# Expert 0's gate and up weights loaded early and split during the output-projection loop, with the weight-slot buffers rearranged

A Trainium2 kernel in raw Bass, reviewed for correctness before it was run.

## The reference

~~~python
import math
import jax, jax.numpy as jnp
from jax import lax
import numpy as np
D_MODEL = 1024
BATCH = 1
SEQ = 1024
DEPTH = 1
DEC_BATCH = 8
DEC_SEQ = 1
PAST_LEN = 1024
PAGE_SIZE = 128
GLA_HEADS = 4
GLA_DK = D_MODEL // 16
GLA_DV = D_MODEL // 8
GLA_RANK = 16
GLA_TAU = 16.0
GLA_CHUNK = 16
DIFF_HEADS = 4
DIFF_HEAD_DIM = D_MODEL // 16
DIFF_V_DIM = 2 * DIFF_HEAD_DIM
Q_BLOCK = 128
GLA_QK = GLA_HEADS * GLA_DK
GLA_V = GLA_HEADS * GLA_DV
DIFF_QK = DIFF_HEADS * 2 * DIFF_HEAD_DIM
DIFF_V = DIFF_HEADS * DIFF_V_DIM
D_IN = 2 * GLA_QK + 2 * GLA_V + GLA_RANK + 2 * DIFF_QK + DIFF_V
D_MIX = GLA_V + DIFF_V
N_GROUPS = 4
EXPERTS_PER_GROUP = 4
N_EXPERTS = N_GROUPS * EXPERTS_PER_GROUP
EXPERT_FF = D_MODEL // 4
TOP_K_IN_GROUP = 2
EPS = 1e-6
kernel_name = 'hymba_gla_diffattn_hier_moe_step'
def rmsnorm(x, g):
    xf = x.astype(jnp.float32)
    y = xf * lax.rsqrt(jnp.mean(xf * xf, axis=-1, keepdims=True) + EPS)
    return (y * g.astype(jnp.float32)).astype(x.dtype)
def project_heads(h, w_in, w_a2, b_a):
    B, L, _ = h.shape
    z = h @ w_in
    sizes = (GLA_QK, GLA_QK, GLA_V, GLA_V, GLA_RANK, DIFF_QK, DIFF_QK, DIFF_V)
    idx = [int(i) for i in np.cumsum(sizes)[:-1]]
    gq, gk, gv, gr, g_lr, dq, dk, dv = jnp.split(z, idx, axis=-1)
    log_a = jax.nn.log_sigmoid((g_lr @ w_a2 + b_a).astype(jnp.float32)) / GLA_TAU
    return (gq.reshape(B, L, GLA_HEADS, GLA_DK), gk.reshape(B, L, GLA_HEADS, GLA_DK),
            gv.reshape(B, L, GLA_HEADS, GLA_DV), gr,
            log_a.reshape(B, L, GLA_HEADS, GLA_DK),
            dq.reshape(B, L, DIFF_HEADS, 2 * DIFF_HEAD_DIM),
            dk.reshape(B, L, DIFF_HEADS, 2 * DIFF_HEAD_DIM),
            dv.reshape(B, L, DIFF_HEADS, DIFF_V_DIM))
def gla_chunked(q, k, v, log_a, s0):
    B, L, H, DK = q.shape
    DV = v.shape[-1]
    C = GLA_CHUNK
    pad = (-L) % C
    NC = (L + pad) // C
    def blocks(t):
        t = jnp.pad(t.astype(jnp.float32), ((0, 0), (0, pad), (0, 0), (0, 0)))
        return t.reshape(B, NC, C, H, t.shape[-1]).transpose(0, 3, 1, 2, 4)
    qc = blocks(q) * (GLA_DK ** -0.5)
    kc = blocks(k)
    vc = blocks(v)
    bc = jnp.cumsum(blocks(log_a), axis=3)
    causal = jnp.tril(jnp.ones((C, C), dtype=bool))[:, :, None]
    rel = bc[..., :, None, :] - bc[..., None, :, :]
    decay = jnp.where(causal, jnp.exp(jnp.where(causal, rel, 0.0)), 0.0)
    scores = jnp.einsum('bhnid,bhnjd,bhnijd->bhnij', qc, kc, decay)
    o_intra = jnp.einsum('bhnij,bhnjv->bhniv', scores, vc)
    b_last = bc[..., -1:, :]
    u = jnp.einsum('bhncd,bhncv->nbhdv', kc * jnp.exp(b_last - bc), vc)
    a_chunk = jnp.exp(b_last[..., 0, :]).transpose(2, 0, 1, 3)
    def step(s, inp):
        a, uu = inp
        return a[..., None] * s + uu, s
    s_final, s_start = lax.scan(step, s0.astype(jnp.float32), (a_chunk, u))
    o_inter = jnp.einsum('bhncd,nbhdv->bhncv', qc * jnp.exp(bc), s_start)
    o = (o_intra + o_inter).transpose(0, 2, 3, 1, 4).reshape(B, NC * C, H, DV)[:, :L]
    return o.astype(v.dtype), s_final.astype(s0.dtype)
def diff_attend(q, k, v, lam, q_pos, k_pos):
    q1, q2 = jnp.split(q, 2, axis=-1)
    k1, k2 = jnp.split(k, 2, axis=-1)
    mask = k_pos[None, :] <= q_pos[:, None]
    scale = DIFF_HEAD_DIM ** -0.5
    def probs(qa, ka):
        s = jnp.einsum('bqhd,bkhd->bhqk', qa, ka).astype(jnp.float32) * scale
        return jax.nn.softmax(jnp.where(mask, s, -jnp.inf), axis=-1)
    w = probs(q1, k1) - lam * probs(q2, k2)
    return jnp.einsum('bhqk,bkhv->bqhv', w.astype(v.dtype), v)
def diff_attn_prompt(q, k, v, lam):
    B, L, H, E = q.shape
    nb = L // Q_BLOCK
    qb = q.reshape(B, nb, Q_BLOCK, H, E).transpose(1, 0, 2, 3, 4)
    k_pos = jnp.arange(L)
    def one(args):
        i, qi = args
        return diff_attend(qi, k, v, lam, i * Q_BLOCK + jnp.arange(Q_BLOCK), k_pos)
    o = lax.map(one, (jnp.arange(nb), qb))
    return o.transpose(1, 0, 2, 3, 4).reshape(B, L, H, -1)
def hier_moe(h, w_rg, b_rg, w_re, b_re, w_gate, w_up, w_down):
    B, L, D = h.shape
    t = h.reshape(B * L, D)
    lg = (t @ w_rg).astype(jnp.float32) + b_rg
    pg = jax.nn.softmax(lg, axis=-1)
    g = jnp.argmax(lg, axis=-1)
    p_top = jnp.take_along_axis(pg, g[:, None], axis=-1)
    le_all = jnp.einsum('td,gde->tge', t, w_re)
    le = jnp.take_along_axis(le_all, g[:, None, None], axis=1)[:, 0].astype(jnp.float32) + b_re[g]
    top_v, top_i = lax.top_k(le, TOP_K_IN_GROUP)
    w2 = jax.nn.softmax(top_v, axis=-1) * p_top
    ids = g[:, None] * EXPERTS_PER_GROUP + top_i
    gates = jnp.sum(jax.nn.one_hot(ids, N_EXPERTS, dtype=jnp.float32) * w2[..., None], axis=1)
    hid = jax.nn.silu(jnp.einsum('td,edf->tef', t, w_gate)) * jnp.einsum('td,edf->tef', t, w_up)
    hid = hid * gates[..., None].astype(hid.dtype)
    out = jnp.einsum('tef,efd->td', hid, w_down)
    return out.reshape(B, L, D)
def hybrid_layer(x, p, lam, lam_init, s0, past_k, past_v):
    (norm1, w_in, w_a2, b_a, gla_g, diff_g, w_out, norm2,
     w_rg, b_rg, w_re, b_re, w_gate, w_up, w_down) = p
    B, L, _ = x.shape
    h = rmsnorm(x, norm1)
    gq, gk, gv, gr, log_a, dq, dk, dv = project_heads(h, w_in, w_a2, b_a)
    gla_o, s_new = gla_chunked(gq, gk, gv, log_a, s0)
    gla_o = rmsnorm(gla_o, gla_g) * jax.nn.silu(gr).reshape(B, L, GLA_HEADS, GLA_DV)
    if past_k is None:
        diff_o = diff_attn_prompt(dq, dk, dv, lam)
    else:
        past_len = past_k.shape[1]
        keys = jnp.concatenate([past_k, dk], axis=1)
        vals = jnp.concatenate([past_v, dv], axis=1)
        diff_o = diff_attend(dq, keys, vals, lam, past_len + jnp.arange(L), jnp.arange(past_len + L))
    diff_o = rmsnorm(diff_o, diff_g) * (1.0 - lam_init)
    mix = jnp.concatenate([gla_o.reshape(B, L, GLA_V), diff_o.reshape(B, L, DIFF_V)], axis=-1)
    x = x + mix @ w_out
    x = x + hier_moe(rmsnorm(x, norm2), w_rg, b_rg, w_re, b_re, w_gate, w_up, w_down)
    return x, dk, dv, s_new
def setup_inputs(seed: int = 0) -> dict:
    key = jax.random.key(seed)
    ks = jax.random.split(key, 32)
    n_pages = PAST_LEN // PAGE_SIZE
    n_used = DEC_BATCH * n_pages
    n_pool = n_used + max(1, n_used // 4)
    def nrm(k, shape, scale):
        return jax.random.normal(k, shape, jnp.float32) * scale
    return {
        'x_prompt': nrm(ks[0], (BATCH, SEQ, D_MODEL), 1.0),
        'x_sample': nrm(ks[1], (DEC_BATCH, DEC_SEQ, D_MODEL), 1.0),
        'cache_k': nrm(ks[2], (DEPTH, n_pool, PAGE_SIZE, DIFF_HEADS, 2 * DIFF_HEAD_DIM), 1.0),
        'cache_v': nrm(ks[3], (DEPTH, n_pool, PAGE_SIZE, DIFF_HEADS, DIFF_V_DIM), 1.0),
        'state_gla': nrm(ks[4], (DEPTH, DEC_BATCH, GLA_HEADS, GLA_DK, GLA_DV), 1.0),
        'page_table': jax.random.permutation(ks[5], n_pool)[:n_used].reshape(DEC_BATCH, n_pages).astype(jnp.int32),
        'norm1_g': 1.0 + nrm(ks[6], (DEPTH, D_MODEL), 0.05),
        'w_in': nrm(ks[7], (DEPTH, D_MODEL, D_IN), D_MODEL ** -0.5),
        'w_a2': nrm(ks[8], (DEPTH, GLA_RANK, GLA_QK), GLA_RANK ** -0.5),
        'b_a': nrm(ks[9], (DEPTH, GLA_QK), 0.1),
        'gla_norm_g': 1.0 + nrm(ks[10], (DEPTH, GLA_DV), 0.05),
        'lambda_q1': nrm(ks[11], (DEPTH, DIFF_HEAD_DIM), 0.1),
        'lambda_k1': nrm(ks[12], (DEPTH, DIFF_HEAD_DIM), 0.1),
        'lambda_q2': nrm(ks[13], (DEPTH, DIFF_HEAD_DIM), 0.1),
        'lambda_k2': nrm(ks[14], (DEPTH, DIFF_HEAD_DIM), 0.1),
        'diff_norm_g': 1.0 + nrm(ks[15], (DEPTH, DIFF_V_DIM), 0.05),
        'w_out': nrm(ks[16], (DEPTH, D_MIX, D_MODEL), D_MIX ** -0.5),
        'norm2_g': 1.0 + nrm(ks[17], (DEPTH, D_MODEL), 0.05),
        'w_router_g': nrm(ks[18], (DEPTH, D_MODEL, N_GROUPS), D_MODEL ** -0.5),
        'b_router_g': nrm(ks[19], (DEPTH, N_GROUPS), 0.01),
        'w_router_e': nrm(ks[20], (DEPTH, N_GROUPS, D_MODEL, EXPERTS_PER_GROUP), D_MODEL ** -0.5),
        'b_router_e': nrm(ks[21], (DEPTH, N_GROUPS, EXPERTS_PER_GROUP), 0.01),
        'w_gate': nrm(ks[22], (DEPTH, N_EXPERTS, D_MODEL, EXPERT_FF), D_MODEL ** -0.5),
        'w_up': nrm(ks[23], (DEPTH, N_EXPERTS, D_MODEL, EXPERT_FF), D_MODEL ** -0.5),
        'w_down': nrm(ks[24], (DEPTH, N_EXPERTS, EXPERT_FF, D_MODEL), EXPERT_FF ** -0.5),
        'norm_f_g': 1.0 + nrm(ks[25], (D_MODEL,), 0.05),
    }
def reference(x_prompt, x_sample, cache_k, cache_v, state_gla, page_table,
              norm1_g, w_in, w_a2, b_a, gla_norm_g, lambda_q1, lambda_k1, lambda_q2, lambda_k2,
              diff_norm_g, w_out, norm2_g, w_router_g, b_router_g, w_router_e, b_router_e,
              w_gate, w_up, w_down, norm_f_g):
    dec_b, n_pages = page_table.shape
    page = cache_k.shape[2]
    past_len = n_pages * page
    xp, xs = x_prompt, x_sample
    kp_l, vp_l, sp_l, ks_l, vs_l, ss_l = [], [], [], [], [], []
    for l in range(DEPTH):
        lam_init = 0.8 - 0.6 * math.exp(-0.3 * l)
        lam = (jnp.exp(jnp.sum((lambda_q1[l] * lambda_k1[l]).astype(jnp.float32)))
               - jnp.exp(jnp.sum((lambda_q2[l] * lambda_k2[l]).astype(jnp.float32))) + lam_init)
        p = (norm1_g[l], w_in[l], w_a2[l], b_a[l], gla_norm_g[l], diff_norm_g[l], w_out[l], norm2_g[l],
             w_router_g[l], b_router_g[l], w_router_e[l], b_router_e[l], w_gate[l], w_up[l], w_down[l])
        s0 = jnp.zeros((xp.shape[0], GLA_HEADS, GLA_DK, GLA_DV), xp.dtype)
        xp, kp, vp, sp = hybrid_layer(xp, p, lam, lam_init, s0, None, None)
        past_k = cache_k[l, page_table].reshape(dec_b, past_len, DIFF_HEADS, 2 * DIFF_HEAD_DIM)
        past_v = cache_v[l, page_table].reshape(dec_b, past_len, DIFF_HEADS, DIFF_V_DIM)
        xs, ks_, vs_, ss = hybrid_layer(xs, p, lam, lam_init, state_gla[l], past_k, past_v)
        kp_l.append(kp); vp_l.append(vp); sp_l.append(sp)
        ks_l.append(ks_); vs_l.append(vs_); ss_l.append(ss)
    y_prompt = rmsnorm(xp, norm_f_g)
    y_sample = rmsnorm(xs, norm_f_g)
    k_prompt = jnp.stack(kp_l, axis=0)
    v_prompt = jnp.stack(vp_l, axis=0)
    gla_prompt = jnp.stack(sp_l, axis=0)
    k_sample = jnp.stack(ks_l, axis=0)
    v_sample = jnp.stack(vs_l, axis=0)
    gla_sample = jnp.stack(ss_l, axis=0)
    return (y_prompt, y_sample, k_prompt, v_prompt, gla_prompt, k_sample, v_sample, gla_sample)
_drawn_inputs = setup_inputs
def setup_inputs(seed=0):
    import zlib
    import numpy as np
    out = dict(_drawn_inputs(seed))
    spreads = {}
    factors = {'b_router_g': 4.384, 'b_router_e': 5.61}
    for name, (base, spread) in spreads.items():
        noise = np.random.default_rng([zlib.crc32(name.encode()), seed]).standard_normal(out[name].shape)
        drawn = base * np.exp(spread * noise) if base else spread * noise
        out[name] = __import__('jax').numpy.asarray(drawn.astype(out[name].dtype))
    for name, factor in factors.items():
        out[name] = (out[name] * factor).astype(out[name].dtype)
    return out
~~~

## The kernel before

This version passed the check below.

Parts that the change does not touch are left out, as marked.

~~~python
import math
from contextlib import ExitStack
import concourse.bass as bass
from concourse import mybir
F32 = mybir.dt.float32
F16 = mybir.dt.float16
I32 = mybir.dt.int32
ALU = mybir.AluOpType
ACT = mybir.ActivationFunctionType
AX = mybir.AxisListType.X
P = 128
D = 1024
KC = D // P
SEQ = 1024
NB = 8
T = SEQ + NB
NT = SEQ // P
H = 4
DK, DV = 64, 128
RANK = 16
PAST = 1024
PAGE = 128
NPG = PAST // PAGE
CH = 344
NG, EPG, NE = 4, 4, 16
FF = 256
FIXED = 3
CAP_TOP, CAP_STEP = 212, 12
CAPS = [208] * FIXED + [max(P, CAP_TOP - CAP_STEP * j) for j in range(NE - FIXED)]
CAP = max(CAPS)
MORE = 80
FULL = FIXED + 1
SCL = 2.0 ** -14
SKIP = 1 << 20
NOV = 16
COLS = 2 * NE
SC = 64.0
ISC2 = 1.0 / (SC * SC)
EPS = 1e-6
TAU = 16.0
LAM_INIT = 0.8 - 0.6 * math.exp(-0.3 * 0)
NEG = -1e30
BIG = 60000.0
DQ, GQK, CODE, GV, GR, DKG, DVG = range(7)
GROUPS = [("T", 1552, 512), ("T", 0, 512), ("T", 1536, RANK), ("N", 512, 512), ("N", 1024, 512),
          ("T", 2064, 512), ("N", 2576, 512)]
HALVES = []
# ... lines 48 to 50 left out
HALVES_TO = [max(i for i, h in enumerate(HALVES) if h[0] <= g) + 1 for g in range(len(GROUPS))]
# ... lines 52 to 65 left out
UNITS = proj_units()
UNIT_AT = {u: i for i, u in enumerate(UNITS)}
UNITS_TO = [sum(1 for u in UNITS if u[0] <= g) for g in range(len(GROUPS))]
DEC = {n: i + 1 for i, n in enumerate(("max", "exp_in", "sums", "masked", "new_in", "out1", "out2", "weights",
                                       "normed"))}
DEC_AT = 4
KCH = 4 * NB
VQ = 2 * NPG
VQ_ONE = 4
OV_ROUTE = 14
OV_ACT = {n: i + 1 for i, n in enumerate(("weights_hi", "tokens_hi", "exp", "log", "sigmoid", "hidden_hi", "y"))}
OV_VEC = {n: i + 1 for i, n in enumerate(("weights_lo", "tokens_lo", "silu", "hidden", "hidden_lo", "y"))}
OV_PE = {n: i + 1 for i, n in enumerate(("tokens", "gate_up", "down"))}
MIXED = NT + 1
N_PAR = 3 + 1 + 4 + 1 + NG + 3
FIRST = 3
X_SEM = [(0, 1), (1, 1), (2, 1), (3, 2), (3, 2), (4, 2), (4, 2), (5, 2), (5, 2)]
GR_BANKS = 2
PB = 4
# ... lines 85 to 102 left out
BANK, NTH = unit_banks()
def build(nc, I, O):
    ctx = ExitStack()
    with ctx:
        def sb(name, shape, dt=F32):
            return ctx.enter_context(nc.sbuf_tensor(name, shape, dt))
        def sem(name):
            return ctx.enter_context(nc.semaphore(name))
        ps = ctx.enter_context(nc.psum_tensor("ps", [P, 8, 512], F32))
# ... lines 112 to 223 left out
        sexp = sb("sexp", [1, NE], I32)
        iof = sb("iof", [P, P])
        tokid = sb("tokid", [P, 9])
        strict16 = sb("strict16", [P, P], F16)
        ones16 = sb("ones16", [P, P], F16)
        mst = [w_reg[:, 6144 * i:6144 * (i + 1)] for i in range(2)]
        gate = [kv[:, t // 4, 512 * (t % 4):512 * (t % 4) + 512] if t < NT else junk[:, 512:1024]
                for t in range(NT + 1)]
        f16 = lambda ap: ap.bitcast(F16)
        gu = [[mix_reg[:, 0:1024], mix_reg[:, 1024:2048], mix_reg[:, 2048:3072], mix_reg[:, 3072:4096],
               mix_reg[:, 4096:5120], mix_reg[:, 5120:6144]],
              [mix_reg[:, 6144:7168], mix_reg[:, 7168:8192], dg_reg[:, 9216:10240], dg_reg[:, 10240:11264],
               dg_reg[:, 11264:12288], gs_reg[:, 0:1024]]]
        egh, egl, euh, eul = [[f16(gu[i][j]).rearrange("p (k f) -> p k f", k=KC) for i in range(2)]
                              for j in range(4)]
        edh, edl = [[f16(gu[i][j]).rearrange("p (k f) -> p k f", k=2) for i in range(2)] for j in (4, 5)]
        xg = hT_reg[:, 0:4096].bitcast(F16).rearrange("p (s g c) -> p s g c", s=2, g=2)
        xT = hT_reg[:, 4096:4096 + 2 * KC * CAP].bitcast(F16).rearrange("p (s l k t) -> p s l k t", s=2, l=2, k=KC)
        yb = kv
        eg = junk[:, 0:2 * CAP]
        hid = junk[:, 2 * CAP:4 * CAP]
        hidh = gt[:, 0, 0:2 * CAP].bitcast(F16).rearrange("p (s f t) -> p s f t", s=2, f=2)
# ... lines 246 to 382 left out
        qd = nc.dram_tensor("q_scratch", [NB, 512], F32, kind="Internal").ap()
        h2d = nc.dram_tensor("h2_scratch", [1 + T, 2 * D], F16, kind="Internal").ap()
        yd = nc.dram_tensor("y_scratch", [2 * T, D], F32, kind="Internal").ap()
# ... lines 386 to 389 left out
        UN = NT * H
        VBUF = [0 if k < VQ_ONE else (k - VQ_ONE + 1) % 3 for k in range(VQ)]
        VNTH = [VBUF[:k + 1].count(VBUF[k]) for k in range(VQ)]
        VBEFORE = [max([i for i in range(k) if VBUF[i] == VBUF[k]], default=-1) for k in range(VQ)]
        WO_AT = (3, 6, 9, 12)
# ... lines 395 to 403 left out
        REQ = [("d", i) for i in range(NT)] + [("x", t) for t in range(DEC_AT + 1)] + [("dec", 0)] \
# ... lines 405 to 456 left out
        def hidden_before(e):
            return e - 1 if one_bank(e) and one_bank(e - 1) else e
        def expert_parts(s, lo):
            dst = (egl, eul, edl) if lo else (egh, euh, edh)
            return [(dst[j][s], mst[s][:, 2048 * j:2048 * (j + 1)].rearrange("p (k f) -> p k f", k=2 if j == 2 else KC),
# ... lines 462 to 515 left out
        def _(sp):
            def load_x(t):
                sp.dma_start(xt(t), x_p[t] if t < NT else x_s).then_inc(s_x[X_SEM[t][0]], 16)
            def load_half(n):
                if n >= 2:
# ... lines 521 to 594 left out
            def load_wo(c):
                if c >= 2:
                    sp.wait_ge(s_wol, c - 1)
                else:
                    sp.wait_ge(s_wl, len(HALVES))
                sp.dma_start(stage[c % 2].rearrange("p (k n) -> p k n", k=2),
                             w_o[:, 2 * c:2 * c + 2]).then_inc(s_wo[c % 2], 16)
            for t in range(NT + 1):
                u = UNIT_AT[(DVG, t, 0)]
                sp.wait_ge(s_ev[BANK[u]], NTH[u])
                dst = O["v_prompt"][0, 0, t * P:(t + 1) * P].rearrange("p h e -> p (h e)") if t < NT \
                    else O["v_sample"][0, :, 0].rearrange("b h e -> b (h e)")
                sp.dma_start(dst, vd[0:rows(t), t]).then_inc(s_out, 16)
            for c in range(KC // 2):
                load_wo(c)
            sp.wait_ge(s_wTe, FILL0[UN])
            sp.wait_ge(s_pv, UN)
            for t in range(-2, NT + 1):
                if t + 2 <= NT:
                    if t >= 0:
                        sp.wait_ge(s_x1, 2 * (t + 1))
                    sp.dma_start(xr[0:rows(t + 2), t % 2], x_p[t + 2] if t + 2 < NT else x_s).then_inc(s_xr[t % 2], 16)
                if t >= 0:
                    sp.wait_ge(s_h2h, t + 1)
                    sp.wait_ge(s_h2l, t + 1)
                    sp.dma_start(h2d[1 + t * P:1 + t * P + rows(t)], h2s[0:rows(t), t % 2]).then_inc(s_h2o[t % 2], 16)
            sp.dma_start(h2d[0:1].rearrange("o (a b) -> (o a) b", a=16), zer16[0:16]).then_inc(s_h2o[1], 16)
            def expert(e):
                if e < FIXED:
                    return slice(e, e + 1)
                return bass.ds(sp.value_load(sexp[0:1, e:e + 1], min_val=0, max_val=NE - 1), 1)
            def load(w, sub, x, s, sems):
                src = I[w][0, x].rearrange("e (k p) f -> p (e k) f", p=P)
                sp.dma_start(mst[s][:, 2048 * sub:2048 * (sub + 1)].rearrange("p (k f) -> p k f", k=src.shape[1]),
                             src).then_inc(sems[s], 16)
            def load_gate_up(e):
                x = expert(e)
                load("w_gate", 0, x, e % 2, s_mw)
                load("w_up", 1, x, e % 2, s_mw)
            def load_down(e):
                load("w_down", 2, expert(e), e % 2, s_mwd)
            def slot(e):
                if e + 3 < NE:
                    sp.wait_ge(s_mlo, 2 * e + 4)
                    if e + 3 == FIXED:
                        sp.wait_ge(s_re, 4)
                    load_gate_up(e + 3)
                if e + 2 < NE:
                    sp.wait_ge(s_mld, e + 1)
                    load_down(e + 2)
            sp.wait_ge(s_om, 2 * (NT + 1))
            for e in range(2):
                load_gate_up(e)
                load_down(e)
            sp.wait_ge(s_mlo, 2)
            load_gate_up(2)
            for e in range(NE):
                slot(e)
            def overflow():
                with sp.Fori(0, NOV) as j:
                    sp.wait_ge(s_ovv, len(OV_VEC) * j + OV_ROUTE)
                    e = sp.value_load(oexp[0:1, bass.ds(j, 1)], min_val=0, max_val=NE - 1)
                    for i, w in enumerate((I["w_gate"], I["w_up"], I["w_down"])):
                        src = w[0, bass.ds(e, 1)].rearrange("e (k p) f -> p (e k) f", p=P)
                        sp.dma_start(mst[0][:, 2048 * i:2048 * (i + 1)].rearrange("p (k f) -> p k f", k=src.shape[1]),
                                     src).then_inc(s_ovw, 16)
                sp.wait_ge(s_ovy, 16 * NOV)
            when_overflow(sp, overflow)
# ... lines 663 to 665 left out
            for t in range(NT + 1):
                sp.wait_ge(s_fo, t + 1)
                dst = O["y_prompt"][0, t * P:(t + 1) * P] if t < NT else O["y_sample"].rearrange("b l d -> (b l) d")
                sp.dma_start(dst, fin[0:rows(t), t % 2]).then_inc(s_fout[t % 2], 16)
            sp.wait_ge(s_fout[0], 16 * 5)
            sp.wait_ge(s_fout[1], 16 * 4)
# ... lines 672 to 674 left out
        def _(pool):
# ... lines 676 to 746 left out
            link(pool.tensor_tensor(dod, dod, vout[:, 2], ALU.add))
            pool.tensor_tensor(dod, dod, vout[:, 3], ALU.add).then_inc(s_dcm, 1)
            for i in range(NT):
                power("d", i)
            for r in REQ[NT:REQ.index(("f", 0))]:
                power(*r)
            def split_first(done, s, part):
                dst, src, hi = expert_parts(s, 1)[part]
                pool.tensor_tensor(dst, src, hi, ALU.subtract).then_inc(done, 1)
            for part in range(2):
                pool.wait_ge(s_mh2, part + 1)
                split_first(s_mlo, 0, part)
            pool.wait_ge(s_mhd, 1)
            split_first(s_mld, 0, 2)
            def gather(e):
                if e >= 2:
                    pool.wait_ge(s_eT, 4 * (e - 1))
                for g, r in parts(e):
                    rows_at = bass.IndirectOffsetOnAxis(ap=tok[0:r, 2 * e + g:2 * e + g + 1], axis=0)
                    pool.indirect_dma_start(out=xg[0:r, e % 2, g, :], out_offset=None, in_=h2d[:, :],
                                            in_offset=rows_at, bounds_check=T, oob_is_err=False
                                            ).then_inc(s_gx[e % 2], 16)
            def scatter(e):
# ... lines 770 to 775 left out
            pool.wait_ge(s_rtr, NT + 2)
            pool.wait_ge(s_h2o[0], 16 * 5)
            pool.wait_ge(s_h2o[1], 16 * 4)
            gather(0)
            gather(1)
            for part in range(2):
                pool.wait_ge(s_mh2, part + 3)
                split_first(s_mlo, 1, part)
            pool.wait_ge(s_route, 1)
# ... lines 785 to 805 left out
        def _(act):
# ... lines 807 to 819 left out
            def split_w(n):
# ... lines 821 to 823 left out
                act.wait_ge(s_w[n % 2], 16 * (n // 2 + 1))
                act.activation(w_slot(slot_h, n), w_stage(n), ACT.Copy, scale=SC).then_inc(s_wh, 1)
            def split_group(g):
                for n in range(HALVES_TO[g - 1] if g else 0, HALVES_TO[g]):
                    split_w(n)
            def h_hi(t):
                r = rows(t)
                for b in range(2):
                    bank = 4 + 2 * (t % 2) + b
                    act.wait_ge(s_xT, t + 1)
                    act.activation(hTh[:, 4 * b:4 * b + 4, span(t)],
                                   ps[:, bank, 0:4 * r].rearrange("p (k t) -> p k t", k=4),
                                   ACT.Copy).then_inc(s_hh, 1)
            def read_proj(g, blk, j, out, in_, scale, **kw):
                u = UNIT_AT[(g, blk, j)]
                act.wait_ge(s_mm, u + 1)
                return act.activation(out, in_, ACT.Copy, scale=scale, **kw), u
            def read_hi(u):
                g, blk, j = UNITS[u]
                act.wait_ge(s_mm, u + 1)
                act.activation((qdh if g == DQ else kdh)[:, blk, CH * j:CH * (j + 1)], ps[:, BANK[u], 0:CH], ACT.Copy,
                               scale=SC * ISC2).then_inc(s_hi, 1)
            def plain_read(u):
                g, blk, j = UNITS[u]
                act.wait_ge(s_mm, u + 1)
                act.activation(*plain_target(g, blk, j), ACT.Copy,
                               scale=plain_scale(g, blk)).then_inc(s_ev[BANK[u]], 1)
            def plain_reads(g, first=0):
                for u, (gg, _, _) in enumerate(UNITS):
# ... lines 853 to 875 left out
            act.wait_ge(s_xn, NT + 1)
            act.activation(qn, ps[0:NB, 4, :], ACT.Copy, scale=1.0 / SC).then_inc(s_knr, 1)
            act.wait_ge(s_knr, 1)
            act.dma_start(qd, qn).then_inc(s_qd, 16)
# ... lines 880 to 886 left out
            act.wait_ge(s_dec, DEC["exp_in"])
            act.activation(dsc, dsc, ACT.Exp, scale=DK ** -0.5).then_inc(s_deca, 1)
            squares = [NT + 1]
            def out_square(r, t, h):
# ... lines 891 to 898 left out
            def gate_read(t):
# ... lines 900 to 907 left out
                act.activation(gt[0:r, t % 2], ps[0:r, BANK[u], :], ACT.Exp, scale=-ISC2)
                act.activation(gate[t][0:r], ps[0:r, BANK[u], :], ACT.Copy, scale=ISC2).then_inc(s_ev[BANK[u]], 1)
                act.wait_ge(s_ev[BANK[u]], NTH[u])
                link(act.activation(gt[0:r, t % 2], gt[0:r, t % 2], ACT.Ln, bias=1.0))
                act.activation(gt[0:r, t % 2], gt[0:r, t % 2], ACT.Exp, scale=-1.0).then_inc(s_ge, 1)
            for p in range(2):
                act.wait_ge(s_zr, 3 * p + 3)
# ... lines 915 to 920 left out
                for i, buf in enumerate((ea, ek, eb, ed)):
                    act.wait_ge(s_arg, 4 * p + i + 1)
                    act.activation(buf, buf, ACT.Exp, scale=1.0 / TAU).then_inc(s_exp, 1)
                    if i == 1:
                        gate_read(4 * p + 1)
                act.activation(es, bc, ACT.Exp, scale=1.0 / TAU).then_inc(s_exp, 1)
                gate_read(4 * p + 2)
                gate_read(4 * p + 3)
# ... lines 929 to 959 left out
            for t in range(NT + 1):
                r = rows(t)
                u = UNIT_AT[(DVG, t, 0)]
                if u % 2 == 0:
                    act.wait_ge(s_mm, u + 1)
                    act.activation(*plain_target(DVG, t, 0), ACT.Copy, scale=ISC2).then_inc(s_ev[BANK[u]], 1)
                act.wait_ge(s_kn, t + 2)
                if t >= 4:
                    act.wait_ge(s_kout[t % 4], 16 * (t // 4))
                act.activation(knat[0:r, t % 4], ps[0:r, 4 + (t + 1) % 2, :], ACT.Copy,
                               scale=1.0 / SC).then_inc(s_knr, 1)
                act.wait_ge(s_knr, t + 2)
                dst = O["k_prompt"][0, 0, t * P:(t + 1) * P].rearrange("p h e -> p (h e)") if t < NT \
                    else O["k_sample"][0, :, 0].rearrange("b h e -> b (h e)")
                act.dma_start(dst, knat[0:r, t % 4]).then_inc(s_kout[t % 4], 16)
            for i in range(4):
                act.wait_ge(s_kout[i], 16 * (NT // 4 + (i == 0)))
            def split_wo(c):
                act.wait_ge(s_wo[c % 2], 16 * (c // 2 + 1))
                act.activation(woh[:, 2 * c:2 * c + 2], stage[c % 2].rearrange("p (k n) -> p k n", k=2), ACT.Copy,
                               scale=SC).then_inc(s_woh, 1)
            for u in range(UN + 7):
                if u < UN:
                    i, h = u // H, u % H
                    n = (i + 1) * P
                    for m in range(2):
                        act.wait_ge(s_nm, 2 * u + m + 1)
                        if u >= 3 and m == 0:
                            act.wait_ge(s_wT, FILL0[u - 2])
                        act.activation(prob[:, u % 3, m, 0:n], scores(u, m), ACT.Exp, scale=DK ** -0.5 * ISC2,
                                       bias=mxn[:, u % 2, m:m + 1],
                                       accum_out=rsum[:, i % 3, h, m:m + 1]).then_inc(s_p, 1)
                if 2 <= u < UN + 2:
                    v = u - 2
                    i = v // H
                    for f in range(fills(v)):
                        w = min(4, i + 1 - 4 * f)
                        act.wait_ge(s_wT, FILL0[v] + f + 1)
                        if v >= 2 and f == 0:
                            act.wait_ge(s_pv, v - 1)
                        act.activation(wT[:, v % 2, 4 * f:4 * f + w], ps[:, 4 + (FILL0[v] + f) % 2, 0:P * w].rearrange(
                            "p (j q) -> p j q", j=w), ACT.Copy).then_inc(s_wTe, 1)
                if u in WO_AT:
                    split_wo(WO_AT.index(u))
                if u == 3:
                    act.wait_ge(s_dec, DEC["new_in"])
                    act.activation(dex, dex, ACT.Exp, scale=DK ** -0.5).then_inc(s_deca, 1)
                if u == 8:
                    act.wait_ge(s_vq, VQ)
# ... lines 1009 to 1011 left out
                if u % H == 3 and 7 <= u < UN + 7:
                    i = (u - 7) // H
                    act.wait_ge(s_pv, H * (i + 1))
                    for h in range(H):
                        if i or h:
                            act.wait_ge(s_dsq, H * i + h)
                        act.activation(junk[:, 0:DV], ps[:, 6 + i % 2, DV * h:DV * h + DV], ACT.Square,
                                       scale=rinv[:, i % 3, h, 0:1], accum_out=ss[:, 4 * i + h:4 * i + h + 1]
                                       ).then_inc(s_dsq, 1)
                if u % H == 2 and 10 <= u:
                    attn_hi_on(act, (u - 10) // H)
            for t in range(NT + 2):
                if t <= NT:
                    r = rows(t)
                    act.wait_ge(s_x1, 2 * (t + 1))
                    if t == DEC_AT + 1:
                        act.wait_ge(s_deca, 2 + H)
                    elif t:
                        act.wait_ge(s_x1q, t)
                    else:
                        act.wait_ge(s_dsq, UN)
                    act.activation(junk[0:r], x1[0:r, t], ACT.Square, accum_out=ss[0:r, t:t + 1]).then_inc(s_x1q, 1)
                    act.wait_ge(s_h2, t + 1)
                    if t >= 2:
                        act.wait_ge(s_h2o[t % 2], 16 * (t // 2))
                        act.wait_ge(s_h2T, t - 1)
                    act.activation(h2s[0:r, t % 2, 0:D], h2[0:r, t % 2], ACT.Copy).then_inc(s_h2h, 1)
                if t == DEC_AT:
                    act.wait_ge(s_dcm, 1)
# ... lines 1041 to 1056 left out
                    act.activation(h2T[:, v % 2, 0, :, 0:r], bank16(4)[:, 0:8 * r].rearrange("p (k t) -> p k t", k=KC),
                                   ACT.Copy)
                    act.activation(h2T[:, v % 2, 1, :, 0:r], bank16(5)[:, 0:8 * r].rearrange("p (k t) -> p k t", k=KC),
                                   ACT.Copy).then_inc(s_hTh, 1)
            act.wait_ge(s_h2, NT + 1)
            act.dma_start(gbc[:], I["norm_f_g"].partition_broadcast(P)).then_inc(s_g1, 16)
            for i in range(2):
                act.wait_ge(s_re, i + 1)
                act.activation(*((egx, eg4) if i == 0 else (dd, dd)), ACT.Exp).then_inc(s_rex, 1)
            def split_gate_up(e, j):
                act.wait_ge(s_mw[e % 2], 32 * (e // 2 + 1))
                dst, src, _ = expert_parts(e % 2, 0)[j]
                act.activation(dst, src, ACT.Copy, scale=SC).then_inc(s_mh2, 1)
            def split_down(s, loaded):
                act.wait_ge(s_mwd[s], loaded)
                dst, src, _ = expert_parts(s, 0)[2]
                act.activation(dst, src, ACT.Copy, scale=SC).then_inc(s_mhd, 1)
            def read_tokens(e, f):
                c = CAPS[e]
                act.wait_ge(s_eT, 4 * e + f + 1)
                act.activation(xT[:, e % 2, f // 2, 4 * (f % 2):4 * (f % 2) + 4, 0:c],
                               bank16(0)[:, 0:4 * c].rearrange("p (k t) -> p k t", k=4), ACT.Copy).then_inc(s_ea, 1)
            def slot(e):
                s = e % 2
                if e != NE:
                    c = CAPS[e]
                    g = eg[:, 0:2 * c]
                    act.wait_ge(s_gup, e + 1)
                    act.activation(g, gate_up(e)[0], ACT.Exp, scale=-ISC2).then_inc(s_sg, 1)
                    act.wait_ge(s_sg, 3 * e + 1)
                    act.activation(g, g, ACT.Ln, bias=1.0).then_inc(s_sg, 1)
                    act.wait_ge(s_sg, 3 * e + 2)
                    act.activation(g, g, ACT.Exp, scale=-1.0).then_inc(s_sg, 1)
                    if e != NE - 1:
                        read_tokens(e + 1, 0)
# ... lines 1092 to 1105 left out
                        ins = act.activation(yb[0:r, v % 2, D * g:D * g + 512], ps[0:r, 4 + 2 * g, :], ACT.Copy,
                                             scale=ISC2)
                    ins.then_inc(s_ya, 1)
                if e + 2 < NE:
                    split_gate_up(e + 2, 1)
                if e + 1 < NE:
                    if e != 0:
                        act.wait_ge(s_down, downs(e - 1))
                    split_down(1 - s, 16 * ((e + 1) // 2 + 1))
            for s, part, loaded, n, done in ((0, 0, s_mw, 32, s_mh2), (0, 1, s_mw, 32, s_mh2), (0, 2, s_mwd, 16, s_mhd),
                                             (1, 0, s_mw, 32, s_mh2), (1, 1, s_mw, 32, s_mh2)):
                act.wait_ge(loaded[s], n)
                dst, src, _ = expert_parts(s, 0)[part]
                act.activation(dst, src, ACT.Copy, scale=SC)
                act.activation(src, src, ACT.Copy, scale=SC).then_inc(done, 1)
            read_tokens(0, 0)
            read_tokens(0, 2)
            for e in range(NE + 1):
                slot(e)
            def overflow():
                with act.Fori(0, NOV) as j:
                    def v(n):
                        return len(OV_VEC) * j + (OV_ROUTE + OV_VEC[n])
                    def p(n):
# ... lines 1130 to 1138 left out
                    act.wait_ge(s_ovp, p("gate_up"))
                    act.activation(ove, ps[:, 2, 0:2 * P], ACT.Exp, scale=-ISC2).then_inc(s_ova, 1)
                    act.wait_ge(s_ova, a("exp"))
                    act.activation(ove, ove, ACT.Ln, bias=1.0).then_inc(s_ova, 1)
                    act.wait_ge(s_ova, a("log"))
                    act.activation(ove, ove, ACT.Exp, scale=-1.0).then_inc(s_ova, 1)
                    act.wait_ge(s_ovv, v("hidden"))
                    act.activation(ovhh, ovhid.rearrange("p (f t) -> p f t", f=2), ACT.Copy).then_inc(s_ova, 1)
                    act.wait_ge(s_ovp, p("down"))
                    act.activation(yb[:, 0, 0:512], ps[:, 4, :], ACT.Copy, scale=ISC2).then_inc(s_ova, 1)
            when_overflow(act, overflow)
            for t in range(NT + 1):
# ... lines 1151 to 1156 left out
        def _(dve):
# ... lines 1158 to 1243 left out
            for u in range(4, 12):
# ... lines 1245 to 1247 left out
                if u == 6:
                    dve.wait_ge(s_par, 16 * N_PAR)
                    dve.tensor_scalar(glag[:], glag[:], SC, None, ALU.mult).then_inc(s_glag, 1)
                    for i in range(2):
                        ins = dve.tensor_tensor_reduce(kv[:, 1, DK * i:DK * i + DK], lams[:, 2 * i], lams[:, 2 * i + 1],
# ... lines 1253 to 1410 left out
            def split_wo(c):
                dve.wait_ge(s_woh, c + 1)
                dve.scalar_tensor_tensor(wol[:, 2 * c:2 * c + 2], stage[c % 2].rearrange("p (k n) -> p k n", k=2), SC,
                                         woh[:, 2 * c:2 * c + 2], ALU.mult, ALU.subtract).then_inc(s_wol, 1)
            def normed(kind, t, n):
                pr, cr = rcol(kind, t)
# ... lines 1417 to 1485 left out
                        hs = slice(DV * h, DV * h + DV)
                        ins = dve.scalar_tensor_tensor(gt[:, i % 2, hs], ps[:, 6 + i % 2, hs], f[:, h:h + 1], dgain[:],
                                                       ALU.mult, ALU.mult)
                    ins.then_inc(s_dn, 1)
            dve.wait_ge(s_par, 16 * N_PAR)
            link(dve.tensor_scalar(wrh[:], wr[:], SC, None, ALU.mult))
            dve.scalar_tensor_tensor(wrl[:], wr[:], SC, wrh[:], ALU.mult, ALU.subtract).then_inc(s_wrs, 1)
            dve.wait_ge(s_g1, 32)
            link(dve.tensor_scalar(gbc[:], gbc[:], SC, None, ALU.mult))
            for t in range(NT + 3):
                if t <= NT:
                    r = rows(t)
                    dve.wait_ge(s_xr[t % 2], 16 * (t // 2 + 1))
                    for half in range(2):
                        cs = slice(512 * half, 512 * half + 512)
                        dve.wait_ge(s_om, 2 * t + half + 1)
                        dve.scalar_tensor_tensor(x1[0:r, t, cs], ps[0:r, 2 * (t % 2) + half, :], ISC2, xr[0:r, t % 2, cs],
                                                 ALU.mult, ALU.add).then_inc(s_x1, 1)
                    dve.wait_ge(s_x1q, t + 1)
                    normed("x", t, D)
                    dve.scalar_tensor_tensor(h2[0:r, t % 2], x1[0:r, t], rst[0:r, t:t + 1], gbc[0:r], ALU.mult,
                                             ALU.mult).then_inc(s_h2, 1)
                    if t >= 2:
                        dve.wait_ge(s_h2o[t % 2], 16 * (t // 2))
                        dve.wait_ge(s_h2T, t - 1)
                    dve.wait_ge(s_h2h, t + 1)
                    dve.tensor_tensor(h2s[0:r, t % 2, D:2 * D], h2[0:r, t % 2], h2s[0:r, t % 2, 0:D],
                                      ALU.subtract).then_inc(s_h2l, 1)
                if t == DEC_AT:
                    dve.wait_ge(s_deca, 2 + H)
# ... lines 1516 to 1613 left out
            link(dve.scalar_tensor_tensor(r_v, r_neg, -1.0, picked, ALU.mult, ALU.max))
            link(dve.tensor_scalar(r_none, picked, 0.0, float(SKIP), ALU.is_equal, ALU.mult))
            dve.tensor_scalar(r_neg, picked, 0.0, float(T), ALU.is_lt, ALU.mult)
            link(dve.tensor_tensor(r_v, r_v, r_none, ALU.add))
            dve.tensor_copy(tok[:, 2 * FULL:COLS], r_v[:, 2 * FULL:])
            dve.scalar_tensor_tensor(dest[:, 0:COLS], r_v, -1.0, r_neg, ALU.add, ALU.add)
            dve.wait_ge(s_rex, 2)
            link(dve.tensor_reduce(r_s, egx, AX, ALU.add))
            link(dve.reciprocal(r_pt, r_s))
            def split_gate_up(s, n):
                for j, (dst, src, hi) in enumerate(expert_parts(s, 1)[0:2]):
                    dve.wait_ge(s_mh2, n + (j + 1))
                    dve.scalar_tensor_tensor(dst, src, SC, hi, ALU.mult, ALU.subtract).then_inc(s_mlo, 1)
            def split_down(s, n):
                dve.wait_ge(s_mhd, n + 1)
                dst, src, hi = expert_parts(s, 1)[2]
                dve.scalar_tensor_tensor(dst, src, SC, hi, ALU.mult, ALU.subtract).then_inc(s_mld, 1)
            def read_tokens(e, f):
                c = CAPS[e]
                dve.wait_ge(s_eT, 4 * e + f + 1)
                dve.tensor_copy(xT[:, e % 2, f // 2, 4 * (f % 2):4 * (f % 2) + 4, 0:c],
                                bank16(1)[:, 0:4 * c].rearrange("p (k t) -> p k t", k=4)).then_inc(s_ev2, 1)
            def slot(e):
                s = e % 2
                if e != NE:
                    c = CAPS[e]
# ... lines 1640 to 1644 left out
                    dve.wait_ge(s_s1, e + 1)
                    dve.scalar_tensor_tensor(h, gate_up(e)[1], ISC2 * SC, g, ALU.mult, ALU.mult).then_inc(s_hf, 1)
                    if e != NE - 1:
                        read_tokens(e + 1, 3)
# ... lines 1649 to 1654 left out
                    if e >= 3:
                        dve.wait_ge(s_yo[v % 2], y_sent(e - 3))
                    for g, r in parts(v):
                        dve.wait_ge(s_down, downs(e - 2) + 2 * g + 2)
                        ins = dve.tensor_scalar(yb[0:r, v % 2, D * g + 512:D * g + D], ps[0:r, 5 + 2 * g, :], ISC2, None,
                                                ALU.mult)
                    ins.then_inc(s_yv, 1)
                if e == 0:
                    dve.wait_ge(s_mlo, 4)
                    dve.wait_ge(s_mld, 1)
                if e + 2 < NE:
                    split_gate_up(s, 2 * e + 4)
                if e + 1 < NE:
                    split_down(1 - s, e + 1)
            read_tokens(0, 1)
            read_tokens(0, 3)
            link(dve.tensor_scalar(r_s, dd, 1.0, None, ALU.add))
            link(dve.reciprocal(r_s, r_s))
            link(dve.tensor_tensor(gates[:, 0], r_s, r_pt, ALU.mult))
            dve.tensor_tensor(gates[:, 1], gates[:, 0], dd, ALU.mult)
            link(dve.scalar_tensor_tensor(r_oc, n_all, -float(CAP_TOP), r_capm, ALU.add, ALU.subtract))
            link(dve.tensor_tensor(r_cmp, r_oc.unsqueeze(2).to_broadcast([P, 16, 8]),
                                   r_thr.unsqueeze(1).to_broadcast([P, 16, 8]), ALU.is_gt))
# ... lines 1678 to 1692 left out
            def overflow():
                done = [0]
                def step(ins):
                    done[0] += 1
                    ins.then_inc(s_ovv, 1)
                    dve.wait_ge(s_ovv, done[0])
                dve.tensor_scalar(ov_iop, iof[:], SCL, None, ALU.mult)
                dve.tensor_scalar(ov_ioc, iof[:, 0:NOV], P * SCL, None, ALU.mult)
# ... lines 1701 to 1765 left out
        def _(pe):
# ... lines 1767 to 1808 left out
            def next_x(blk, j):
                t = FIRST + UNIT_AT[(DQ, blk, j)]
                if t <= NT:
                    x_transpose(t)
            def natural(n, t, hi, lo):
                r = rows(t)
                if n >= 2:
# ... lines 1816 to 1900 left out
            def sample_out():
# ... lines 1902 to 1907 left out
                ins.then_inc(s_ks, 1)
            def mix_transpose(n, t, src, ready, count):
                r = rows(t)
                pe.wait_ge(ready, count)
# ... lines 1912 to 1944 left out
            QUADS_AT = [(3,), (4,), (5, 6), (7,), (8, 9), (10,), (11, 12), (13,), (14, 15)]
# ... lines 1946 to 1955 left out
            def product(t):
                r = rows(t)
                pe.wait_ge(s_wol, KC // 2)
                pe.wait_ge(s_ml, MIXED + t + 1)
                pe.wait_ge(s_p, 2 * UN)
                if t >= 2:
                    pe.wait_ge(s_x1, 2 * (t - 1))
                for half in range(2):
                    cs = slice(512 * half, 512 * half + 512)
                    for k in range(KC):
                        ins = split_mm(ps[0:r, 2 * (t % 2) + half, :], mixh[:, k, span(t)], mixl[:, k, span(t)],
                                       woh[:, k, cs], wol[:, k, cs], k == 0, k == KC - 1)
                    ins.then_inc(s_om, 1)
            for u in range(len(UNITS) - PB, len(UNITS)):
                pe.wait_ge(s_ev[BANK[u]], NTH[u])
            pe.wait_ge(s_knr, NT + 2)
            for u in range(UN + 7):
# ... lines 1973 to 1998 left out
                if 2 <= u < UN + 2:
# ... lines 2000 to 2002 left out
                    for f in range(fills(v)):
                        k = FILL0[v] + f
                        if k >= 2:
                            pe.wait_ge(s_wTe, k - 1)
                        w = min(4, i + 1 - 4 * f)
                        for j in range(w):
# ... lines 2009 to 2011 left out
                if 3 <= u < UN + 3:
                    v = u - 3
                    i, h = v // H, v % H
                    pe.wait_ge(s_wTe, FILL0[v + 1])
                    if h == 0 and i == 1:
                        pe.wait_ge(s_dec, DEC["out2"])
                    if h == 0 and i >= 2:
                        pe.wait_ge(s_ml, MIXED + i - 1)
                    for j in range(i + 1):
                        ins = pe.matmul(ps[:, 6 + i % 2, DV * h:DV * h + DV], wT[:, v % 2, j], vd[:, j, DV * h:DV * h + DV],
                                        start=j == 0, stop=j == i)
                    ins.then_inc(s_pv, 1)
                if u in (1, 3):
                    m = u // 2
# ... lines 2026 to 2036 left out
            for t in range(NT + 3):
# ... lines 2038 to 2044 left out
                if 1 <= t <= NT + 1:
                    v = t - 1
                    r = rows(v)
                    pe.wait_ge(s_h2h, v + 1)
                    pe.wait_ge(s_h2l, v + 1)
                    if v:
                        pe.wait_ge(s_hTh, v)
                    else:
                        pe.wait_ge(s_wTe, FILL0[UN])
                    for lo in range(2):
                        for k in range(KC):
# ... lines 2056 to 2172 left out
_INS = ["x_prompt", "x_sample", "cache_k", "cache_v", "state_gla", "page_table", "norm1_g", "w_in", "w_a2", "b_a",
        "gla_norm_g", "lambda_q1", "lambda_k1", "lambda_q2", "lambda_k2", "diff_norm_g", "w_out", "norm2_g",
        "w_router_g", "b_router_g", "w_router_e", "b_router_e", "w_gate", "w_up", "w_down", "norm_f_g"]
_OUTS = [("y_prompt", (1, SEQ, D)), ("y_sample", (NB, 1, D)), ("k_prompt", (1, 1, SEQ, H, 2 * DK)),
         ("v_prompt", (1, 1, SEQ, H, DV)), ("gla_prompt", (1, 1, H, DK, DV)), ("k_sample", (1, NB, 1, H, 2 * DK)),
         ("v_sample", (1, NB, 1, H, DV)), ("gla_sample", (1, NB, H, DK, DV))]
def kernel(**inputs):
# ... lines 2180 to 2184 left out
    ins = {n: nc.dram_tensor("in_" + n, a.shape, mybir.dt.from_np(a.dtype), kind="ExternalInput").ap()
           for n, a in arrays.items()}
    outs = {n: nc.dram_tensor("out_" + n, shape, F32, kind="ExternalOutput").ap() for n, shape in _OUTS}
# ... lines 2188 to 2191 left out
~~~

## The change

The change hides the start of the expert phase behind the output projection. Expert 0's gate and up weights are fetched as soon as the `w_out` staging area has been consumed, and ACT and DVE split them into fp16 high and low parts between tiles of the x1/h2 loop. Slot 0's gate and up buffers move out of `mix_reg`, which the projection still reads, into `dg_reg` and `gs_reg`. Pool no longer splits expert 0: DVE does all three of its low parts, and Pool keeps only expert 1's gate and up.

~~~diff
--- before.py
+++ after.py
@@ -229,12 +229,11 @@
         mst = [w_reg[:, 6144 * i:6144 * (i + 1)] for i in range(2)]
         gate = [kv[:, t // 4, 512 * (t % 4):512 * (t % 4) + 512] if t < NT else junk[:, 512:1024]
                 for t in range(NT + 1)]
         f16 = lambda ap: ap.bitcast(F16)
-        gu = [[mix_reg[:, 0:1024], mix_reg[:, 1024:2048], mix_reg[:, 2048:3072], mix_reg[:, 3072:4096],
-               mix_reg[:, 4096:5120], mix_reg[:, 5120:6144]],
-              [mix_reg[:, 6144:7168], mix_reg[:, 7168:8192], dg_reg[:, 9216:10240], dg_reg[:, 10240:11264],
-               dg_reg[:, 11264:12288], gs_reg[:, 0:1024]]]
+        gu = [[dg_reg[:, 9216:10240], dg_reg[:, 10240:11264], dg_reg[:, 11264:12288], gs_reg[:, 0:1024],
+               mix_reg[:, 0:1024], mix_reg[:, 1024:2048]],
+              [mix_reg[:, 1024 * i:1024 * (i + 1)] for i in range(2, 8)]]
         egh, egl, euh, eul = [[f16(gu[i][j]).rearrange("p (k f) -> p k f", k=KC) for i in range(2)]
                               for j in range(4)]
         edh, edl = [[f16(gu[i][j]).rearrange("p (k f) -> p k f", k=2) for i in range(2)] for j in (4, 5)]
         xg = hT_reg[:, 0:4096].bitcast(F16).rearrange("p (s g c) -> p s g c", s=2, g=2)
@@ -606,20 +605,8 @@
                     else O["v_sample"][0, :, 0].rearrange("b h e -> b (h e)")
                 sp.dma_start(dst, vd[0:rows(t), t]).then_inc(s_out, 16)
             for c in range(KC // 2):
                 load_wo(c)
-            sp.wait_ge(s_wTe, FILL0[UN])
-            sp.wait_ge(s_pv, UN)
-            for t in range(-2, NT + 1):
-                if t + 2 <= NT:
-                    if t >= 0:
-                        sp.wait_ge(s_x1, 2 * (t + 1))
-                    sp.dma_start(xr[0:rows(t + 2), t % 2], x_p[t + 2] if t + 2 < NT else x_s).then_inc(s_xr[t % 2], 16)
-                if t >= 0:
-                    sp.wait_ge(s_h2h, t + 1)
-                    sp.wait_ge(s_h2l, t + 1)
-                    sp.dma_start(h2d[1 + t * P:1 + t * P + rows(t)], h2s[0:rows(t), t % 2]).then_inc(s_h2o[t % 2], 16)
-            sp.dma_start(h2d[0:1].rearrange("o (a b) -> (o a) b", a=16), zer16[0:16]).then_inc(s_h2o[1], 16)
             def expert(e):
                 if e < FIXED:
                     return slice(e, e + 1)
                 return bass.ds(sp.value_load(sexp[0:1, e:e + 1], min_val=0, max_val=NE - 1), 1)
@@ -632,8 +619,22 @@
                 load("w_gate", 0, x, e % 2, s_mw)
                 load("w_up", 1, x, e % 2, s_mw)
             def load_down(e):
                 load("w_down", 2, expert(e), e % 2, s_mwd)
+            sp.wait_ge(s_wol, KC // 2)
+            load_gate_up(0)
+            sp.wait_ge(s_wTe, FILL0[UN])
+            sp.wait_ge(s_pv, UN)
+            for t in range(-2, NT + 1):
+                if t + 2 <= NT:
+                    if t >= 0:
+                        sp.wait_ge(s_x1, 2 * (t + 1))
+                    sp.dma_start(xr[0:rows(t + 2), t % 2], x_p[t + 2] if t + 2 < NT else x_s).then_inc(s_xr[t % 2], 16)
+                if t >= 0:
+                    sp.wait_ge(s_h2h, t + 1)
+                    sp.wait_ge(s_h2l, t + 1)
+                    sp.dma_start(h2d[1 + t * P:1 + t * P + rows(t)], h2s[0:rows(t), t % 2]).then_inc(s_h2o[t % 2], 16)
+            sp.dma_start(h2d[0:1].rearrange("o (a b) -> (o a) b", a=16), zer16[0:16]).then_inc(s_h2o[1], 16)
             def slot(e):
                 if e + 3 < NE:
                     sp.wait_ge(s_mlo, 2 * e + 4)
                     if e + 3 == FIXED:
@@ -641,14 +642,14 @@
                     load_gate_up(e + 3)
                 if e + 2 < NE:
                     sp.wait_ge(s_mld, e + 1)
                     load_down(e + 2)
-            sp.wait_ge(s_om, 2 * (NT + 1))
-            for e in range(2):
-                load_gate_up(e)
-                load_down(e)
             sp.wait_ge(s_mlo, 2)
             load_gate_up(2)
+            sp.wait_ge(s_om, 2 * (NT + 1))
+            load_down(0)
+            load_gate_up(1)
+            load_down(1)
             for e in range(NE):
                 slot(e)
             def overflow():
                 with sp.Fori(0, NOV) as j:
@@ -752,13 +753,8 @@
                 power(*r)
             def split_first(done, s, part):
                 dst, src, hi = expert_parts(s, 1)[part]
                 pool.tensor_tensor(dst, src, hi, ALU.subtract).then_inc(done, 1)
-            for part in range(2):
-                pool.wait_ge(s_mh2, part + 1)
-                split_first(s_mlo, 0, part)
-            pool.wait_ge(s_mhd, 1)
-            split_first(s_mld, 0, 2)
             def gather(e):
                 if e >= 2:
                     pool.wait_ge(s_eT, 4 * (e - 1))
                 for g, r in parts(e):
@@ -1019,9 +1015,19 @@
                                        scale=rinv[:, i % 3, h, 0:1], accum_out=ss[:, 4 * i + h:4 * i + h + 1]
                                        ).then_inc(s_dsq, 1)
                 if u % H == 2 and 10 <= u:
                     attn_hi_on(act, (u - 10) // H)
+            def split_gate_up(e, j):
+                act.wait_ge(s_mw[e % 2], 32 * (e // 2 + 1))
+                dst, src, _ = expert_parts(e % 2, 0)[j]
+                act.activation(dst, src, ACT.Copy, scale=SC).then_inc(s_mh2, 1)
+            def split_down(s, loaded):
+                act.wait_ge(s_mwd[s], loaded)
+                dst, src, _ = expert_parts(s, 0)[2]
+                act.activation(dst, src, ACT.Copy, scale=SC).then_inc(s_mhd, 1)
             for t in range(NT + 2):
+                if t in (2, 5):
+                    split_gate_up(0, t // 4)
                 if t <= NT:
                     r = rows(t)
                     act.wait_ge(s_x1, 2 * (t + 1))
                     if t == DEC_AT + 1:
@@ -1062,16 +1068,8 @@
             act.dma_start(gbc[:], I["norm_f_g"].partition_broadcast(P)).then_inc(s_g1, 16)
             for i in range(2):
                 act.wait_ge(s_re, i + 1)
                 act.activation(*((egx, eg4) if i == 0 else (dd, dd)), ACT.Exp).then_inc(s_rex, 1)
-            def split_gate_up(e, j):
-                act.wait_ge(s_mw[e % 2], 32 * (e // 2 + 1))
-                dst, src, _ = expert_parts(e % 2, 0)[j]
-                act.activation(dst, src, ACT.Copy, scale=SC).then_inc(s_mh2, 1)
-            def split_down(s, loaded):
-                act.wait_ge(s_mwd[s], loaded)
-                dst, src, _ = expert_parts(s, 0)[2]
-                act.activation(dst, src, ACT.Copy, scale=SC).then_inc(s_mhd, 1)
             def read_tokens(e, f):
                 c = CAPS[e]
                 act.wait_ge(s_eT, 4 * e + f + 1)
                 act.activation(xT[:, e % 2, f // 2, 4 * (f % 2):4 * (f % 2) + 4, 0:c],
@@ -1111,14 +1109,13 @@
                 if e + 1 < NE:
                     if e != 0:
                         act.wait_ge(s_down, downs(e - 1))
                     split_down(1 - s, 16 * ((e + 1) // 2 + 1))
-            for s, part, loaded, n, done in ((0, 0, s_mw, 32, s_mh2), (0, 1, s_mw, 32, s_mh2), (0, 2, s_mwd, 16, s_mhd),
-                                             (1, 0, s_mw, 32, s_mh2), (1, 1, s_mw, 32, s_mh2)):
-                act.wait_ge(loaded[s], n)
-                dst, src, _ = expert_parts(s, 0)[part]
+            split_down(0, 16)
+            act.wait_ge(s_mw[1], 32)
+            for dst, src, _ in expert_parts(1, 0)[0:2]:
                 act.activation(dst, src, ACT.Copy, scale=SC)
-                act.activation(src, src, ACT.Copy, scale=SC).then_inc(done, 1)
+                act.activation(src, src, ACT.Copy, scale=SC).then_inc(s_mh2, 1)
             read_tokens(0, 0)
             read_tokens(0, 2)
             for e in range(NE + 1):
                 slot(e)
@@ -1491,9 +1488,19 @@
             link(dve.tensor_scalar(wrh[:], wr[:], SC, None, ALU.mult))
             dve.scalar_tensor_tensor(wrl[:], wr[:], SC, wrh[:], ALU.mult, ALU.subtract).then_inc(s_wrs, 1)
             dve.wait_ge(s_g1, 32)
             link(dve.tensor_scalar(gbc[:], gbc[:], SC, None, ALU.mult))
+            def split_gate_up(e, j):
+                dve.wait_ge(s_mh2, 2 * e + j + 1)
+                dst, src, hi = expert_parts(e % 2, 1)[j]
+                dve.scalar_tensor_tensor(dst, src, SC, hi, ALU.mult, ALU.subtract).then_inc(s_mlo, 1)
+            def split_down(e):
+                dve.wait_ge(s_mhd, e + 1)
+                dst, src, hi = expert_parts(e % 2, 1)[2]
+                dve.scalar_tensor_tensor(dst, src, SC, hi, ALU.mult, ALU.subtract).then_inc(s_mld, 1)
             for t in range(NT + 3):
+                if t in (3, NT):
+                    split_gate_up(0, t // NT)
                 if t <= NT:
                     r = rows(t)
                     dve.wait_ge(s_xr[t % 2], 16 * (t // 2 + 1))
                     for half in range(2):
@@ -1619,16 +1626,9 @@
             dve.scalar_tensor_tensor(dest[:, 0:COLS], r_v, -1.0, r_neg, ALU.add, ALU.add)
             dve.wait_ge(s_rex, 2)
             link(dve.tensor_reduce(r_s, egx, AX, ALU.add))
             link(dve.reciprocal(r_pt, r_s))
-            def split_gate_up(s, n):
-                for j, (dst, src, hi) in enumerate(expert_parts(s, 1)[0:2]):
-                    dve.wait_ge(s_mh2, n + (j + 1))
-                    dve.scalar_tensor_tensor(dst, src, SC, hi, ALU.mult, ALU.subtract).then_inc(s_mlo, 1)
-            def split_down(s, n):
-                dve.wait_ge(s_mhd, n + 1)
-                dst, src, hi = expert_parts(s, 1)[2]
-                dve.scalar_tensor_tensor(dst, src, SC, hi, ALU.mult, ALU.subtract).then_inc(s_mld, 1)
+            split_down(0)
             def read_tokens(e, f):
                 c = CAPS[e]
                 dve.wait_ge(s_eT, 4 * e + f + 1)
                 dve.tensor_copy(xT[:, e % 2, f // 2, 4 * (f % 2):4 * (f % 2) + 4, 0:c],
@@ -1660,13 +1660,13 @@
                                                 ALU.mult)
                     ins.then_inc(s_yv, 1)
                 if e == 0:
                     dve.wait_ge(s_mlo, 4)
-                    dve.wait_ge(s_mld, 1)
                 if e + 2 < NE:
-                    split_gate_up(s, 2 * e + 4)
+                    split_gate_up(e + 2, 0)
+                    split_gate_up(e + 2, 1)
                 if e + 1 < NE:
-                    split_down(1 - s, e + 1)
+                    split_down(e + 1)
             read_tokens(0, 1)
             read_tokens(0, 3)
             link(dve.tensor_scalar(r_s, dd, 1.0, None, ALU.add))
             link(dve.reciprocal(r_s, r_s))
~~~

## The check

The check is the build for the chip, then a run in the instruction-level simulator with its race detector on. The run must end, and the outputs must be finite and agree with the reference within bounds. The ways it can end:

A. it passes
B. a data race: two accesses to the same memory (SBUF, PSUM or DRAM) that nothing orders, a PSUM bank conflict among them
C. a semaphore race: a wait that different increments can meet, or an increment or clear that is not ordered with a wait and can change what the wait sees
D. deadlock or hang: instructions wait on each other for ever, whether the build finds the cycle, the simulator stops, or the run times out
E. NaN or inf turns up in an output or on the way
F. wrong values: finite, but they differ from the reference by more than the check allows
G. a read of memory that was never written or still holds another tile's data, or an access out of bounds
H. the build refuses the kernel: no space, an operand or instruction that the hardware rules do not allow, or a check of the builder such as low-precision accumulation
I. the chip stops the program with an error

## The review, before the run

**Staging.** `load_gate_up(0)` writes `w_reg[:, 0:4096]` after `sp.wait_ge(s_wol, KC // 2)`. DVE raises `s_wol` four times, each after `s_woh`, so both readers of `stage` are finished. Two stages of 2048 columns fill 4096. `woh` and `wol` need 8192, which fits the other 8192 columns of `w_reg`. `load_down(0)` (4096:6144) and both loads of expert 1 still wait for `s_om`. The layout itself is not shown, but the sizes agree.

**Slot buffers.** Slot 0's gate and up now lie in `dg_reg[:, 9216:12288]` and `gs_reg[:, 0:1024]`. `x1` is 9 × 1024 = 9216 columns, which explains the offset. ACT's first write comes at t = 2, after it has seen `s_x1` ≥ 4. By then PE has begun products, which follow all attention matmuls. Slot 0's down buffers and all of slot 1 lie in `mix_reg` and are written only from loads issued after `s_om` ≥ 18. Decode or routing scratch in these `dg_reg`/`gs_reg` columns cannot be excluded. Those columns are now written at t = 2, 3, 5 and 8, well before routing ends.

**Semaphore counts.**
- `s_mw[0]`: 32 from load 0. Load 2 is issued only after `s_mlo` ≥ 2, so ACT's waits for 32 at t = 2 and t = 5 are unambiguous. Slot 0 then waits for 64.
- `s_mh2`: ACT raises it to 1 and 2 in the loop (2 // 4 = 0, 5 // 4 = 1), then to 3 and 4 for expert 1.
- `s_mlo`: DVE gives 1 and 2 at t = 3 and t = 8. Pool gives 3 and 4 after `s_mh2` ≥ 3, which depends on SP's wait for 2. DVE waits for 4 before giving 5.
- `s_mhd` and `s_mld`: one each from `split_down(0, 16)` and DVE's `split_down(0)`. The later counts 2(e+2)+j+1 and e+2 equal the old ones.

**Deadlock.** DVE at t = 3 needs ACT at the start of t = 2, and DVE at t = 8 needs ACT at t = 5. SP issued load 0 before its tile loop. After routing, DVE's `split_down(0)` needs ACT past `s_re` ≥ 2, which DVE raised earlier, and `s_mwd[0]`, which SP issues after `s_mlo` ≥ 2 and `s_om`. There is no cycle.

**Numerics.** Expert 0's source is no longer scaled in place. DVE applies `SC` itself, so the low parts are unchanged. Expert 1 keeps the in-place scale with Pool's plain subtraction.

**Least trusted place.** Pool's deleted waits on `s_mh2` and `s_mhd` also held back `gather(0)`. Its remaining guards are `s_rtr` ≥ NT + 2, `s_h2o[0]` ≥ 80 and `s_h2o[1]` ≥ 64. `s_h2o[1]` receives four tile stores (t = 1, 3, 5, 7) plus the zero-row store `h2d[0:1]`, 80 in all. A wait for 64 therefore does not cover the zero row that empty slots may gather.

Before the change, Pool's `s_mhd` wait placed it behind `load_down(0)`, a later DMA on the same SP queue. The Trainium skill's DMA page says completion on such a queue is not in order. Now even that chain is gone.

In time, the zero row is sent right after the last h2 tile, while the gather waits for routing, so the data should be there. The earlier version's pass suggests the detector accepts the short count. However, it may have relied on queue order, in which case this is a DRAM race.

The `xg` destination looks safe: token indices depend on every router tile, hence on the earlier users of that region.

Chances: A 50, B 33, C 5, D 3, E 2, F 5, G 1, H 1, I 0.

Forecast: A

## The result

The version failed with a semaphore race.

~~~text
SemaphoreRace: Pool (I-2776) waits for semaphore $206 h2_out1 >= 64, which can be met by SP (I-2036) (incremented it to 64) and also by SP (I-2040) (incremented it to 80): on hardware the wait may pass after either.
~~~

## The repair

A later version passed the same check. Against the failing version:

~~~diff
--- before.py
+++ after.py
@@ -765,19 +765,19 @@
             def scatter(e):
                 pool.wait_ge(s_ya, e + 1)
                 pool.wait_ge(s_yv, e + 1)
                 for g, r in parts(e):
                     pool.indirect_dma_start(out=yd[:, :], out_offset=bass.IndirectOffsetOnAxis(
                         ap=dest[0:r, 2 * e + g:2 * e + g + 1], axis=0), in_=yb[0:r, e % 2, D * g:D * g + D],
                         in_offset=None, bounds_check=2 * T - 1, oob_is_err=False).then_inc(s_yo[e % 2], 16)
             pool.wait_ge(s_rtr, NT + 2)
             pool.wait_ge(s_h2o[0], 16 * 5)
-            pool.wait_ge(s_h2o[1], 16 * 4)
+            pool.wait_ge(s_h2o[1], 16 * 5)
             gather(0)
             gather(1)
             for part in range(2):
                 pool.wait_ge(s_mh2, part + 3)
                 split_first(s_mlo, 1, part)
             pool.wait_ge(s_route, 1)
             for e in range(NE):
                 if e + 2 < NE:
                     gather(e + 2)
~~~

## Why

**The counts.** SP raises `s_h2o[t % 2]` by 16 for each tile store in the loop `for t in range(-2, NT + 1)`, with NT = 8. The stores at t = 0, 2, 4, 6 and 8 bring `s_h2o[0]` to 80. Those at t = 1, 3, 5 and 7 bring `s_h2o[1]` to 64. After the loop, `sp.dma_start(h2d[0:1]...).then_inc(s_h2o[1], 16)` stores the zero row and brings `s_h2o[1]` to 80.

Pool waits for `pool.wait_ge(s_h2o[1], 16 * 4)`, which is one increment short of the total. The store at t = 7 satisfies that wait, and so does the zero-row store.

The message gives the same two values: I-2036 incremented to 64 and I-2040 to 80. At t = 8 no `xr` load is issued, because t + 2 exceeds NT. Two waits and one store therefore lie between the two instructions, which fits the distance of four.

**Why the earlier version passed.** The short wait was already there. In front of it Pool had `pool.wait_ge(s_mh2, part + 1)` twice and `pool.wait_ge(s_mhd, 1)`. ACT raised those after `s_mw[0]` and `s_mwd[0]`, which came from expert 0's loads. SP issued those loads after the zero-row store. When Pool reached its wait for 64, the increment to 80 was therefore already behind it in that chain, provided that a later DMA on a queue counts as finishing after an earlier one, and it no longer mattered which increment met the wait.

**What the change removed.** Pool's three waits for expert 0 are deleted. `load_gate_up(0)` now stands before the tile loop, so it no longer follows the zero-row store. `load_down(0)` still follows that store, but Pool does not wait for its split before the first two gathers. Pool's remaining guards before `gather(0)` are `s_rtr` ≥ NT + 2, `s_h2o[0]` ≥ 80 and the short wait.

The last store behind `s_h2o[0]` is the one at t = 8, which SP issues before the zero row. `s_rtr` is raised in lines left out, and the message shows that it did not order the zero-row increment. Pool's waits on `s_mh2` for 3 and 4 come only after both gathers. Nothing then tells Pool whether the second increment has happened.

**The repair.** It changes one line, to `pool.wait_ge(s_h2o[1], 16 * 5)`. Only all five increments together can bring the semaphore to 80, so a single set of increments meets the wait. `gather(0)` and `gather(1)`, which read `h2d[:, :]`, now also come after the zero-row store, which nothing printed of the failing version orders before them. This is a cure: the number now counts every producer of `h2d` on that semaphore. The repaired version kept the early load, the rearranged `gu` buffers and the DVE splits, so none of those was wrong in itself, though moving expert 0's splits off Pool took away the waits that had covered the short count.

**Not settled.** The evidence does not show how the checker treats a later DMA on the same queue. It is inferred from the earlier pass that it counts such a DMA as ordering. Whether the checker would also have reported a data race on row 0 was not run. Which empty slots gather row 0 depends on lines left out.

## On a chip

It could do harm on a chip. The Trainium skill's DMA page says that when two DMAs in flight share a semaphore, early engine completions of the second can fill the first's count, so the wait for 64 could pass before the t = 7 store or the zero row has fully landed, and a gather could read stale rows. No chip run is shown. The routing that Pool waits for through `s_rtr`, raised in lines left out, probably gives the stores time to land, but that is timing and not an order.

## The review in hindsight

The review named the exact line, counted 80 against 64, and saw that Pool's deleted waits had covered the gap. It then forecast a pass and gave C only 5, with B as its main alternative.

The step that went wrong is "The earlier version's pass suggests the detector accepts the short count." The earlier pass had been obtained with the deleted waits in place, so it said nothing about the version without them. The review had just written "Now even that chain is gone", which removes the ground for that step. "In time, the zero row is sent right after the last h2 tile" is a remark about likely timing and not an ordering.

The choice of B over C came from asking only which data the wait fails to cover. Under "Semaphore counts" the review called the `s_mw[0]` waits unambiguous because load 2 comes only after `s_mlo` ≥ 2. The same question put to `s_h2o[1]` finds increments to 64 and to 80 with nothing shown to order the second one against Pool's wait, which is ending C as the check words it.

The sentence that completion is not in order on the queue was right. The same DMA page says that placing two DMAs on one queue is no substitute for waiting on the first one's completion semaphore.

## What to carry to other kernels

When a change deletes waits or moves a load earlier, list everything those waits ordered for the instructions after them, not only the work they guarded directly. For each remaining wait on a semaphore that DMAs raise, compare its threshold with the semaphore's full count over all trips; where the threshold is below the total, look for what orders the later increments against the wait. A pass of the earlier version says nothing about a wait whose supporting order has just been removed.
